# A change to a kernel

A Trainium2 kernel in raw Bass. Each change is traced through the code before it is run; then its result is given, and at the end why.

## The inputs

From the reference program:

~~~python
D_MODEL = 1024
BATCH = 1
SEQ = 1024
DEPTH = 1
ATTN_HEADS = 8
ATTN_HEAD_DIM = 64
ATTN_V_DIM = 2 * ATTN_HEAD_DIM
ATTN_WIDTH = ATTN_HEADS * 2 * ATTN_HEAD_DIM
Q_BLOCK = 128
CONV_WIDTH = 512
CONV_K = 3
POOL_WINDOWS = (2, 4, 8, 16)
POOL_GROUP = 128
POOL_WIDTH = POOL_GROUP * len(POOL_WINDOWS)
N_BRANCH = 3
D_FF = -(-8 * D_MODEL // (3 * 256)) * 256
EPS = 1e-6
OFF_Q = 0
OFF_K = OFF_Q + ATTN_WIDTH
OFF_V = OFF_K + ATTN_WIDTH
OFF_CB = OFF_V + ATTN_WIDTH
OFF_CC = OFF_CB + CONV_WIDTH
OFF_CH = OFF_CC + CONV_WIDTH
OFF_POOL = OFF_CH + CONV_WIDTH
OFF_GATE = OFF_POOL + POOL_WIDTH
IN_COLS = OFF_GATE + N_BRANCH * D_MODEL
kernel_name = "hybrid_diffattn_conv_pool_gated"
_drawn_inputs = setup_inputs
def setup_inputs(seed: int = 0) -> dict:
    key = jax.random.key(seed)
    ks = jax.random.split(key, 24)
    f32 = jnp.float32
    nrm = lambda k, shape, fan_in: jax.random.normal(k, shape, f32) * fan_in ** -0.5
    gain = lambda k, shape: 1.0 + 0.02 * jax.random.normal(k, shape, f32)
    L, D = DEPTH, D_MODEL
    return {
        "x": jax.random.normal(ks[0], (BATCH, SEQ, D), f32),
        "g_pre_mix": gain(ks[1], (L, D)),
        "w_in": nrm(ks[2], (L, D, IN_COLS), D),
        "b_gate": 0.02 * jax.random.normal(ks[3], (L, N_BRANCH * D), f32),
        "lambda_q1": 0.1 * jax.random.normal(ks[4], (L, ATTN_HEAD_DIM), f32),
        "lambda_k1": 0.1 * jax.random.normal(ks[5], (L, ATTN_HEAD_DIM), f32),
        "lambda_q2": 0.1 * jax.random.normal(ks[6], (L, ATTN_HEAD_DIM), f32),
        "lambda_k2": 0.1 * jax.random.normal(ks[7], (L, ATTN_HEAD_DIM), f32),
        "subln_g": gain(ks[8], (L, ATTN_V_DIM)),
        "w_attn_proj": nrm(ks[9], (L, ATTN_WIDTH, D), ATTN_WIDTH),
        "conv_w": nrm(ks[10], (L, CONV_K, CONV_WIDTH), CONV_K),
        "w_conv_proj": nrm(ks[11], (L, CONV_WIDTH, D), CONV_WIDTH),
        "pool_w": nrm(ks[12], (L, len(POOL_WINDOWS), POOL_GROUP, POOL_GROUP), POOL_GROUP),
        "pool_scale": 1.0 + 0.1 * jax.random.normal(ks[13], (L, POOL_WIDTH), f32),
        "w_pool_proj": nrm(ks[14], (L, POOL_WIDTH, D), POOL_WIDTH),
        "w_out": nrm(ks[15], (L, D, D), D),
        "g_post_mix": gain(ks[16], (L, D)),
        "g_pre_ffn": gain(ks[17], (L, D)),
        "w_gate_up": nrm(ks[18], (L, D, 2 * D_FF), D),
        "w_down": nrm(ks[19], (L, D_FF, D), D_FF),
        "g_post_ffn": gain(ks[20], (L, D)),
    }
def setup_inputs(seed=0):
    import zlib
    import numpy as np
    out = dict(_drawn_inputs(seed))
    spreads = {}
    factors = {'b_gate': 8.0,
     'lambda_k1': 4.161,
     'lambda_q2': 4.429,
     'subln_g': 6.254,
     'g_post_mix': 3.472,
     'g_pre_ffn': 3.462,
     'g_post_ffn': 18.538,
     'pool_scale': 2.692}
    for name, (base, spread) in spreads.items():
        noise = np.random.default_rng([zlib.crc32(name.encode()), seed]).standard_normal(out[name].shape)
        drawn = base * np.exp(spread * noise) if base else spread * noise
        out[name] = __import__('jax').numpy.asarray(drawn.astype(out[name].dtype))
    for name, factor in factors.items():
        out[name] = (out[name] * factor).astype(out[name].dtype)
    return out
~~~

## The kernel

This version passes the check below. Parts that the changes do not touch are left out, as marked.

~~~python
import math
from contextlib import ExitStack, contextmanager
import concourse.bass as bass
from concourse import mybir
F32 = mybir.dt.float32
F32R = mybir.dt.float32r
BF16 = mybir.dt.bfloat16
ALU = mybir.AluOpType
ACT = mybir.ActivationFunctionType
AX_X = mybir.AxisListType.X
P = 128
HALF = 512
# ... lines 13 to 15 left out
HH, LL = 0, 1
PASSES = ((HH, HH), (HH, LL), (LL, HH))
class Count:
    def __init__(self):
        self.first, self.step, self.turn = 0, 0, 0
    def at(self, plus=0):
        v = self.first + plus
        return self.turn * self.step + v if self.step else v
    def slot(self, ring, plus=0):
        assert self.step % ring == 0
        return (self.first + plus) % ring
    def rounds(self, ring, plus=0):
        v = (self.first + plus) // ring
        return self.turn * (self.step // ring) + v if self.step else v
    def next(self, by=1):
        self.first += by
@contextmanager
def turns(eng, n, advance):
    before = {c: c.first for c in advance}
# ... lines 35 to 41 left out
def wait_for(eng, sem, value):
    if not isinstance(value, int) or value > 0:
        eng.wait_ge(sem, value)
def wait_apart(eng, passed, sem, value):
    wait_for(eng, sem, value)
    if not isinstance(value, int):
        eng.sem_inc(passed, 1)
def build(nc, x, g_pre_mix, w_in, b_gate, lambda_q1, lambda_k1, lambda_q2, lambda_k2, subln_g,
          w_attn_proj, conv_w, w_conv_proj, pool_w, pool_scale, w_pool_proj, w_out, g_post_mix,
          g_pre_ffn, w_gate_up, w_down, g_post_ffn, out):
    _, S, D = x.shape
# ... lines 53 to 57 left out
    KT = D // P
# ... lines 59 to 70 left out
    with ctx:
        def sem(name):
            return ctx.enter_context(nc.semaphore(name))
# ... lines 74 to 78 left out
        RRAW = RF + 32768
        RRING = RRAW + 8192
        RT = RRING + 16384
        RM = RT + 4096
        RC = RM + 4 * 4096 + 32
        consts_at = [RC]
        def at(name, shape, dt, offset):
            return nc.alloc_sbuf_tensor_at(name, shape, dt, offset=offset)
# ... lines 87 to 94 left out
        hf = at("hf", [P, 2, 2, 2, S], F32R, R1 + 32768)
        w_v = at("w_v", [P, 2, KT, D], F32R, R2)
# ... lines 97 to 110 left out
        hn = at("hn", [P, 2, KT, S], F32R, R2)
# ... lines 112 to 119 left out
        y_row = at("y_row", [P, 2, HV], F32, RF + 28672)
        junk_o = at("junk_o", [P, HV], F32, RF + 28672 + 1024)
        u_lo = at("u_lo", [P, HV], F32, RF + 28672 + 1536)
        u_row = at("u_row", [P, 2, HV], F32, RF + 28672 + 2048)
# ... lines 124 to 129 stand in the diff
        gate = at("gate", [P, 2, S], F32, RM)
        gated = at("gated", [P, 2, HALF], F32, RM + 8192)
        conv_c = at("conv_c", [P, S], F32, RM)
        conv_in = at("conv_in", [P, 2 + S], F32, RM + 4096)
# ... lines 134 to 139 left out
        silu = at("silu", [P, S], F32, RM)
        hf_raw = at("hf_raw", [P, S], F32, RM + 4096)
# ... lines 142 to 167 left out
        ps = ctx.enter_context(nc.psum_tensor("ps", [P, 8, 512], F32))
        TB = (4, 5)
        U_BANK, PROJ_BANK = 6, 7
        def proj_bank(first, part):
            return (U_BANK, PROJ_BANK)[part % 2] if first else PROJ_BANK
        v_dram = nc.dram_tensor("v_scratch", (S, D), F32).ap()
        y_dram = nc.dram_tensor("y_scratch", (HEADS, P, 2 * S), F32).ap()
        x1_dram = nc.dram_tensor("x1_scratch", (S, D), F32).ap()
        raw_landed = [sem(f"raw_landed{i}") for i in range(2)]
        first_landed = [sem(f"first_landed{i}") for i in range(KT // 2)]
        w_hi, w_lo = sem("w_hi"), sem("w_lo")
        groups_done = sem("groups_done")
        evacuated = [sem(f"evacuated{i}") for i in range(4)]
        tr_done = [sem(f"tr_done{i}") for i in range(2)]
        tr_free = [sem(f"tr_free{i}") for i in range(2)]
        tr_hi = sem("tr_hi")
        ident_ready, half_ready, mask_ready = sem("ident_ready"), sem("half_ready"), sem("mask_ready")
# ... lines 185 to 190 left out
        sp_passed, act_passed, pool_passed = sem("sp_passed"), sem("act_passed"), sem("pool_passed")
# ... lines 192 to 209 left out
        hf_hi, hf_lo = sem("hf_hi"), sem("hf_lo")
        sum_zero = sem("sum_zero")
        out_ready = sem("out_ready")
        out_stored = sem("out_stored")
        x1_landed = sem("x1_landed")
        C_ORDER = [((0, 0), (0, 1), (1, 0), (1, 1))] * (KT // 2 - 1) + [((0, 0), (1, 0), (0, 1), (1, 1))]
        def v_part(m):
            return slice(2 * (m % 4), 2 * (m % 4) + 2), slice(HALF * (m // 4), HALF * (m // 4) + HALF)
        def wait_evacuated(eng, g, plus=0):
            eng.wait_ge(evacuated[g.slot(4, plus)], g.rounds(4, plus + 4))
        block = ctx.enter_context(nc.Block())
        @block.sync
        def _(sp):
            n = Count()
            def load(src, cols=P, early=False):
                slot = n.slot(2)
                if not early:
                    wait_apart(sp, sp_passed, w_lo, n.at(-1))
                dst = raw[:, slot, :]
                if cols:
                    dst = dst.rearrange("p (k c) -> p k c", c=cols)[:, 0:src.shape[1], :]
                sp.dma_start(dst, src).then_inc(raw_landed[slot], 16)
                n.next()
            def tile_of(w, first, cols=P):
                return w[0].rearrange("(k p) c -> p k c", p=P)[:, :, bass.ds(first, cols)]
            def v_tile(m):
                k, c = v_part(m)
                return w_in[0, 0:D, OFF_V + c.start:OFF_V + c.stop].rearrange("(k p) c -> p k c", p=P)[:, k, :]
            for m in range(KT // 2):
                sp.dma_start(raw_first[:, m, :].rearrange("p (k c) -> p k c", c=HALF), v_tile(m))\
                    .then_inc(first_landed[m], 16)
            n.next(KT // 2)
            for m in range(KT // 2, KT):
                load(v_tile(m), cols=HALF, early=m < KT // 2 + 2)
            for h in range(2):
                load(tile_of(w_in, OFF_K + P * h))
                load(tile_of(w_in, OFF_Q + P * h))
            with turns(sp, (HEADS - 2) // 2, {n: 4}) as it:
                for j in range(2):
                    load(tile_of(w_in, it * (2 * P) + (OFF_K + P * (2 + j))))
                    load(tile_of(w_in, it * (2 * P) + (OFF_Q + P * (2 + j))))
            with turns(sp, KT // 2, {n: 2}) as it:
                for j in range(2):
                    load(tile_of(w_in, it * (2 * P) + (OFF_GATE + P * j)))
            with turns(sp, KT // 2, {n: 2}) as it:
                for j in range(2):
                    load(tile_of(w_attn_proj, it * (2 * P) + P * j))
            for c in range(4):
                load(tile_of(w_in, OFF_POOL + P * c))
                if c == 0:
                    load(pool_w[0].rearrange("g c d -> c g d"))
            for c in range(CT):
                for off in (OFF_CC, OFF_CH, OFF_CB):
                    load(tile_of(w_in, off + P * c))
            with turns(sp, KT // 4, {n: 6}) as it:
                for j in range(2):
                    for i in range(2):
                        load(tile_of(w_in, it * (4 * P) + (OFF_GATE + D + P * (2 * j + i))))
                    load(tile_of(w_conv_proj, it * (4 * P) + 2 * P * j, 2 * P), 2 * P)
            with turns(sp, KT // 2, {n: 2}) as it:
                for j in range(2):
                    load(tile_of(w_in, it * (2 * P) + (OFF_GATE + 2 * D + P * j)))
            load(tile_of(w_pool_proj, 0, 2 * P), 2 * P)
            for m2 in range(KT // 2):
                if m2 < KT // 2 - 1:
                    load(tile_of(w_pool_proj, 2 * P * (m2 + 1), 2 * P), 2 * P)
                for i in range(2):
                    load(tile_of(w_out, P * (2 * m2 + i)))
            def ffn_chunk(c, last=False):
                load(tile_of(w_gate_up, c * (2 * P) + FF))
                load(tile_of(w_gate_up, c * (2 * P) + P))
                load(tile_of(w_gate_up, c * (2 * P) + (P + FF)))
                if not last:
                    load(tile_of(w_gate_up, (c + 1) * (2 * P)))
                for f in range(2):
                    load(w_down[0, bass.ds(c * (2 * P) + P * f, P), :], 0)
            load(tile_of(w_gate_up, 0))
            ffn_chunk(0)
            with turns(sp, (FC - 3) // 2, {n: 12}) as it:
                ffn_chunk(it * 2 + 1)
                ffn_chunk(it * 2 + 2)
            ffn_chunk(FC - 2)
            ffn_chunk(FC - 1, last=True)
            for i in range(TT):
                sp.wait_ge(out_ready, i + 1)
                sp.dma_start(out[0, P * i:P * (i + 1), :], out_t[:, i, :]).then_inc(out_stored, 16)
            sp.wait_ge(out_stored, 16 * TT)
        @block.gpsimd
        def _(pool):
# ... lines 299 to 382 left out
            def head(par, h, first=False, last=False):
# ... lines 384 to 387 left out
                for i in range(TT):
# ... lines 389 to 392 left out
                    if i == 7 and not first:
                        pool.wait_ge(y_stored[1 - par], heads_out.rounds(2, 1) * 16)
# ... lines 395 to 409 left out
            pool.wait_ge(groups_done, 2 * TT + 4 * (KT - 1))
# ... lines 411 to 419 left out
            def residual(b, i, last=False):
# ... lines 421 to 426 left out
                if not last:
                    pool.wait_ge(x1_stored[b], tile.rounds(2, 2) * 16)
# ... lines 429 to 441 left out
            pool.wait_ge(groups_done, GROUPS - 2 * TT)
# ... lines 443 to 451 left out
        def _(act):
            n, r, g, p = Count(), Count(), Count(), Count()
            tr = [Count(), Count()]
            junk = ps[:, 6:8, :].rearrange("p a b -> p (a b)")
            def copy(dst, src, **kw):
                return act.activation(dst, src, ACT.Copy, **kw)
            def split(dst, elems=1024, cols=0, free=None):
                slot = n.slot(2)
                act.wait_ge(raw_landed[slot], n.rounds(2, 2 - KT // 2) * 16)
                if free:
                    wait_for(act, *free)
                src = raw[:, slot, 0:elems]
                copy(dst, src.rearrange("p (k c) -> p k c", c=cols) if cols else src).then_inc(w_hi, 1)
                n.next()
            def split_ring(free):
                split(ring[:, r.slot(2), HH, :], free=free)
                r.next()
            def split_next():
                split_ring((groups_done, g.at()))
            def transposed_hi(b, dst, blocks=4):
                wait_apart(act, act_passed, tr_done[b], tr[b].at(1))
                copy(dst, ps[:, TB[b], 0:P * blocks].rearrange("p (k t) -> p k t", t=P)).then_inc(tr_hi, 1)
# ... lines 474 to 483 left out
            def x_hi(i):
                for b in range(2):
                    transposed_hi(b, xn[:, HH, 4 * b:4 * b + 4, P * i:P * (i + 1)])
            act.dma_start(x_tile[:, 0, :], x[0, 0:P, :]).then_inc(x_first[0], 16)
            act.dma_start(g_pre_mix_b[:, :], g_pre_mix[0, :].partition_broadcast(P)).then_inc(g1_landed, 16)
            square_x(0)
            for m in range(KT):
                k, c = v_part(m)
                if m < KT // 2:
                    act.wait_ge(first_landed[m], 16)
                    copy(w_v[:, HH, k, c], raw_first[:, m, :].rearrange("p (k c) -> p k c", c=HALF)).then_inc(w_hi, 1)
                    n.next()
                else:
                    split(w_v[:, HH, k, c], cols=HALF)
                if m == 1:
                    act.dma_start(x_tile[:, 1, :], x[0, P:2 * P, :]).then_inc(x_first[1], 16)
                if m == 2:
                    x_hi(0)
                if m == 3:
                    square_x(1)
            for i in range(TT):
                if i + 1 < TT:
                    x_hi(i + 1)
                if i + 2 < TT:
                    square_x(i + 2)
                if i in (3, 5):
                    split_ring(None)
                if i == 3:
                    act.wait_ge(lam_dots, 2)
                    act.activation(lam_exp[:, :], lam_dot[:, :], ACT.Exp).then_inc(lam_exps, 1)
                for half in range(2):
                    act.wait_ge(groups_done, g.at(1))
                    wait_for(act, v_stored[2 * (i % 2) + half], 16 * (i // 2))
                    copy(v_out[:, i % 2, half, :], ps[:, g.slot(4), :]).then_inc(evacuated[g.slot(4)], 1)
                    g.next()
            t, heads_in, heads_out = Count(), Count(), Count()
            def proj_hi_of(par, which, half, first=False):
                act.wait_ge(proj_done, p.at(1))
                copy((kt, qt)[which][:, par, HH, HALF * half:HALF * (half + 1)], ps[:, proj_bank(first, half), :],
                     scale=(1.0, HD ** -0.5)[which]).then_inc(proj_hi, 1)
                p.next()
            def raw_gates(which, half):
                act.wait_ge(proj_done, p.at(1))
                copy(gates_raw[:, which, HALF * half:HALF * (half + 1)], ps[:, PROJ_BANK, :]).then_inc(proj_lo, 1)
# ... lines 528 to 535 left out
            def sigmoid_half(dst, bias_col):
                wait_apart(act, act_passed, groups_done, g.at(1))
                act.activation(dst, ps[:, g.slot(4), :], ACT.Sigmoid, bias=bias_col)\
                    .then_inc(evacuated[g.slot(4)], 1)
# ... lines 540 to 546 left out
            def exps(i, c):
# ... lines 548 to 550 left out
                act.activation(e_t[:, i % 2, c, 0:w],
                               ps[:, 2 * c:2 * c + 2, :].rearrange("p a b -> p (a b)")[:, 0:w], ACT.Exp,
                               bias=neg_max[:, i % 2, c:c + 1], accum_out=sums[:, i % 4, c:c + 1])\
                    .then_inc(exp_done, 1)
            def take_u_lo(i):
                act.wait_ge(pv_done, t.at(-1))
                wait_for(act, u_ready, t.at(-2))
                copy(u_lo[:, :], ps[:, U_BANK, HV:2 * HV]).then_inc(u_lo_ready, 1)
# ... lines 559 to 570 left out
            def split_v(par):
                act.wait_ge(v_landed, heads_in.at(1) * 16)
                wait_for(act, pv_done, heads_in.at(-1) * TT)
                copy(vh[:, par, HH], v_raw[:, :, :]).then_inc(v_hi, 1)
# ... lines 575 to 639 left out
            def take(dst):
                act.wait_ge(groups_done, g.at(1))
                copy(dst, ps[:, g.slot(4), :]).then_inc(evacuated[g.slot(4)], 1)
                g.next()
            def pool_out(c):
                for half in range(2):
                    act.wait_ge(groups_done, g.at(1))
# ... lines 647 to 649 left out
            for c in range(4):
                if c == 0:
                    split(w_pool[:, HH].rearrange("p g c -> p (g c)"), elems=512, free=(groups_done, g.at()))
                split_next()
# ... lines 654 to 659 left out
                copy(dh[:, HH, :], d_raw[:, :]).then_inc(d_hi, 1)
            for c in range(CT):
                split_next()
# ... lines 663 to 666 left out
                split_next()
# ... lines 668 to 670 left out
                split_next()
                for half in range(2):
                    wait_evacuated(act, g)
                    s = slice(HALF * half, HALF * (half + 1))
                    copy(yc[:, HH, c, s], y_raw[:, s]).then_inc(yc_hi, 1)
                    g.next()
            with turns(act, KT // 4, {n: 6, r: 6, g: 16}) as it:
                for j in range(2):
                    for i in range(2):
                        split_next()
# ... lines 681 to 683 left out
                    split_next()
                    g.next(4)
            with turns(act, KT // 2, {n: 2, r: 2, g: 4}) as it:
                for j in range(2):
                    split_next()
                    sigmoid(tokens(gate_c, it * 2 + j), bias_g[:, bass.ds(it * 2 + (2 * KT + j), 1)])
            for m2 in range(KT // 2):
                if m2 < KT // 2 - 1:
                    split_next()
                for m in (2 * m2, 2 * m2 + 1):
# ... lines 694 to 701 stand in the diff
            def hn_hi(i):
                for b in range(2):
                    transposed_hi(b, hn[:, HH, 4 * b:4 * b + 4, bass.ds(i * P, P)])
            def residual(b, i, first=False, last=False):
                if not last:
                    merged_hi(i + 1)
                act.wait_ge(groups_done, g.at(2))
                bank = g.slot(4)
                wait_for(act, x1_squared, tile.at())
                act.activation(junk, ps[:, bank:bank + 2, :].rearrange("p a b -> p (a b)"), ACT.Square,
                               accum_out=ssq[:, b, 1:2]).then_inc(squared, 1)
                g.next(2)
                if not first:
                    hn_hi(i - 1)
                act.wait_ge(x1_ready, tile.at(1))
                act.wait_ge(squared, tile.at(TT + 1))
# ... lines 718 to 724 stand in the diff
                residual(1, it * 2 + 1)
                residual(0, it * 2 + 2)
# ... lines 727 to 752 stand in the diff
                    g.next(16)
            ffn_chunk(1)
            g.next(16)
            ffn_chunk(0, last=True)
# ... lines 757 to 765 left out
        def _(dve):
# ... lines 767 to 773 left out
            def lo(dst, src, hi):
                return dve.tensor_tensor(dst, src, hi.bitcast(F32), ALU.subtract)
            def split(buf, elems=1024, cols=0):
                slot = n.slot(2)
                dve.wait_ge(w_hi, n.at(1))
                src = raw[:, slot, 0:elems]
                lo(buf(LL), src.rearrange("p (k c) -> p k c", c=cols) if cols else src, buf(HH)).then_inc(w_lo, 1)
                n.next()
            def split_next():
                slot = r.slot(2)
                split(lambda s: ring[:, slot, s, :])
                r.next()
            def transposed_lo(b, buf, blocks=4):
                dve.wait_ge(tr_hi, trs.at(1))
                lo(buf(LL), ps[:, TB[b], 0:P * blocks].rearrange("p (k t) -> p k t", t=P), buf(HH))\
                    .then_inc(tr_free[b], 1)
                trs.next()
            def x_rows(i):
                dve.wait_ge(rstd_ready, i + 1)
                wait_for(dve, tr_done[1], i - 1)
                dve.scalar_tensor_tensor(xs_tile[:, i % 2, :], x_tile[:, i % 2, :], rstd[:, i % 2, 0:1],
                                         g_pre_mix_b[:, :], ALU.mult, ALU.mult).then_inc(rows_ready, 1)
            def x_lo(i):
                for b in range(2):
                    transposed_lo(b, lambda s: xn[:, s, 4 * b:4 * b + 4, P * i:P * (i + 1)])
            for m in range(KT):
                k, c = v_part(m)
                if m < KT // 2:
                    dve.wait_ge(w_hi, n.at(1))
                    lo(w_v[:, LL, k, c], raw_first[:, m, :].rearrange("p (k c) -> p k c", c=HALF), w_v[:, HH, k, c])\
                        .then_inc(w_lo, 1)
                    n.next()
                else:
                    split(lambda s: w_v[:, s, k, c], cols=HALF)
                if m == 0:
                    dve.wait_ge(g1_landed, 16)
                    x_rows(0)
                if m == 2:
                    x_lo(0)
                if m == 4:
                    x_rows(1)
            for i in range(TT):
# ... lines 816 to 819 left out
                if i in (3, 5):
                    split_next()
                if i == 2:
                    dve.wait_ge(lam_landed, 16 * 5)
                    for j in range(2):
                        did(dve.tensor_tensor(lam_in[:, 2 * j, :], lam_in[:, 2 * j, :], lam_in[:, 2 * j + 1, :],
                                              ALU.mult))
                        dve.tensor_reduce(lam_dot[:, j:j + 1], lam_in[:, 2 * j, :], AX_X, ALU.add)\
                            .then_inc(lam_dots, 1)
                if i == 4:
# ... lines 830 to 832 left out
                    did(dve.tensor_scalar(g_sub[:, :], g_sub[:, :], 1.0 - LAMBDA_INIT, None, ALU.mult))
                g.next(2)
            t = Count()
            def proj_lo_of(par, which, half, first=False):
                dve.wait_ge(proj_hi, p.at(1))
                buf, s = (kt, qt)[which], slice(HALF * half, HALF * (half + 1))
                dve.scalar_tensor_tensor(buf[:, par, LL, s], ps[:, proj_bank(first, half), :], (1.0, HD ** -0.5)[which],
                                         buf[:, par, HH, s].bitcast(F32), ALU.mult, ALU.subtract)\
# ... lines 841 to 843 left out
            def split_v(par):
                dve.wait_ge(v_hi, heads_in.at(1))
                lo(vh[:, par, LL], v_raw[:, :, :], vh[:, par, HH]).then_inc(v_lo, 1)
                heads_in.next()
            def difference(i):
# ... lines 849 to 851 left out
                did(dve.tensor_scalar(d_scale[:, b:b + 1], sums[:, s, 0:1], rsums[:, s, 1:2], neg_lam[:, :],
                                      ALU.mult, ALU.mult))
                dve.scalar_tensor_tensor(diff[:, b, 0:w], e_t[:, b, 1, 0:w], d_scale[:, b:b + 1],
                                         e_t[:, b, 0, 0:w], ALU.mult, ALU.add).then_inc(diff_ready, 1)
# ... lines 856 to 865 left out
            def sum_u(i):
                dve.wait_ge(u_lo_ready, t.at(-1))
                dve.tensor_tensor(u_row[:, i % 2, :], ps[:, U_BANK, 0:HV], u_lo[:, :], ALU.add).then_inc(u_ready, 1)
# ... lines 869 to 921 left out
            with turns(dve, KT // 2, {n: 2, r: 2, g: 4}) as it:
                for j in range(2):
                    split_next()
                    for half in range(2):
                        dve.wait_ge(groups_done, g.at(1))
                        m = merged[:, bass.ds(it * 2 + j, 1), HALF * half:HALF * (half + 1)]\
                            .rearrange("p a t -> p (a t)")
                        dve.tensor_tensor(m, m, ps[:, g.slot(4), :], ALU.mult).then_inc(evacuated[g.slot(4)], 1)
                        g.next()
            def pool_d(c):
# ... lines 932 to 942 left out
                dve.scalar_tensor_tensor(d_raw[:, w:S], src[:, 16 + w:16 + S], 1.0 / w, u_pad[:, 16 + w:16 + S],
                                         ALU.mult, ALU.subtract).then_inc(d_ready, 1)
                dve.tensor_tensor(d_raw[:, 0:w], first_w[:, 0:w], u_pad[:, 16:16 + w], ALU.subtract)\
                    .then_inc(d_ready, 1)
            def pool_out(c):
                for half in range(2):
                    dve.wait_ge(yp_hi, 2 * c + half + 1)
                    s = slice(HALF * half, HALF * (half + 1))
                    dve.scalar_tensor_tensor(yp[:, LL, c, s], ps[:, g.slot(4), :], scale_p[:, c:c + 1],
                                             yp[:, HH, c, s].bitcast(F32), ALU.mult, ALU.subtract)\
                        .then_inc(evacuated[g.slot(4)], 1)
# ... lines 954 to 956 left out
            for c in range(4):
# ... lines 958 to 965 left out
                lo(dh[:, LL, :], d_raw[:, :], dh[:, HH, :]).then_inc(d_lo, 1)
            for c in range(CT):
# ... lines 968 to 970 left out
                for half in range(2):
                    wait_evacuated(dve, g, -2)
                    dve.wait_ge(groups_done, g.at(1))
                    dve.tensor_tensor(conv_in[:, 2 + HALF * half:2 + HALF * (half + 1)], ps[:, g.slot(4), :],
                                      conv_c[:, HALF * half:HALF * (half + 1)], ALU.mult)\
                        .then_inc(evacuated[g.slot(4)], 1)
# ... lines 977 to 986 left out
                for half in range(2):
                    dve.wait_ge(groups_done, g.at(1))
                    wait_for(dve, yc_hi, 2 * c)
                    s = slice(HALF * half, HALF * (half + 1))
                    dve.tensor_tensor(y_raw[:, s], ps[:, g.slot(4), :], conv_sum[:, s], ALU.mult)\
                        .then_inc(evacuated[g.slot(4)], 1)
                    g.next()
                for half in range(2):
                    dve.wait_ge(yc_hi, 2 * c + half + 1)
                    s = slice(HALF * half, HALF * (half + 1))
                    lo(yc[:, LL, c, s], y_raw[:, s], yc[:, HH, c, s]).then_inc(yc_lo, 1)
            with turns(dve, KT // 4, {n: 6, r: 6, g: 16}) as it:
                for j in range(2):
# ... lines 1000 to 1003 left out
                    for i in range(2):
                        for half in range(2):
                            dve.wait_ge(groups_done, g.at(1))
                            bank = g.slot(4)
                            s = slice(HALF * half, HALF * (half + 1))
                            dve.tensor_tensor(gated[:, half, :], gate[:, i, s], ps[:, bank, :], ALU.mult)\
                                .then_inc(evacuated[bank], 1)
# ... lines 1011 to 1014 left out
            def merged_lo(i):
                slot = r.slot(2)
                dve.wait_ge(m_hi, r.at(1 - m_first))
                lo(ring[:, slot, LL, :].rearrange("p (k t) -> p k t", t=P), merged[:, :, bass.ds(i * P, P)],
                   ring[:, slot, HH, :].rearrange("p (k t) -> p k t", t=P)).then_inc(m_lo, 1)
# ... lines 1020 to 1024 left out
            for m2 in range(KT // 2):
                if m2 < KT // 2 - 1:
                    split_next()
                for j, (m1, half) in enumerate(C_ORDER[m2]):
                    if j in (1, 2):
                        k = 2 * m2 + j - 1
                        split(lambda s: w_o[:, s, :, P * k:P * (k + 1)], cols=P)
# ... lines 1032 to 1034 left out
                    dve.wait_ge(groups_done, g.at(1))
                    m, s = 2 * m2 + m1, slice(HALF * half, HALF * (half + 1))
                    dve.tensor_tensor(gate_c[:, m, s], gate_c[:, m, s], ps[:, g.slot(4), :], ALU.mult)\
                        .then_inc(evacuated[g.slot(4)], 1)
# ... lines 1039 to 1043 left out
            def hn_lo(i):
                for b in range(2):
                    transposed_lo(b, lambda s: hn[:, s, 4 * b:4 * b + 4, bass.ds(i * P, P)])
            def residual(b, i, first=False, last=False):
# ... lines 1048 to 1052 left out
                for half in range(2):
                    s = slice(HALF * half, HALF * (half + 1))
                    dve.scalar_tensor_tensor(row[:, s], ps[:, g.slot(4), :], rstd[:, b, 1:2], g_post_mix_b[:, s],
                                             ALU.mult, ALU.mult).then_inc(evacuated[g.slot(4)], 1)
# ... lines 1057 to 1059 left out
                dve.wait_ge(x_landed[b], tile.rounds(2, TT) * 16)
# ... lines 1061 to 1065 left out
                dve.scalar_tensor_tensor(row[:, :], x1[:, b, :], rstd[:, b, 2:3], g_pre_ffn_b[:, :],
                                         ALU.mult, ALU.mult).then_inc(hn_rows, 1)
                tile.next()
            tr_first = TT + HEADS * (TT + TT // 2)
            dve.wait_ge(g2_landed, 32)
            residual(0, 0, first=True)
            with turns(dve, (TT - 2) // 2, {r: 2, g: 4, tile: 2, trs: 4}) as it:
                residual(1, it * 2 + 1)
                residual(0, it * 2 + 2)
            split_next()
# ... lines 1076 to 1102 stand in the diff
                        dve.wait_ge(groups_done, g.at(1))
# ... lines 1104 to 1110 stand in the diff
                    ffn_chunk(par)
                    add_down()
            ffn_chunk(1)
            add_down()
            ffn_chunk(0, last=True)
            def finish(i):
                b = i % 2
                dve.wait_ge(rstd_ready, 3 * TT + i + 1)
                did(dve.scalar_tensor_tensor(ff_sum[:, i, :], ff_sum[:, i, :], rstd[:, b, 3:4], g_post_ffn_b[:, :],
                                             ALU.mult, ALU.mult))
                dve.tensor_tensor(out_t[:, i, :], x1_again[:, i, :], ff_sum[:, i, :], ALU.add)\
                    .then_inc(out_ready, 1)
            for i in range(TT):
                for half in range(2):
                    dve.wait_ge(groups_done, g.at(1))
                    f = ff_sum[:, i, HALF * half:HALF * (half + 1)]
                    dve.tensor_tensor(f, f, ps[:, g.slot(4), :], ALU.add).then_inc(evacuated[g.slot(4)], 1)
# ... lines 1128 to 1134 left out
        @block.tensor
        def _(pe):
            n, r, g, p = Count(), Count(), Count(), Count()
            tr = [Count(), Count()]
# ... lines 1139 to 1150 stand in the diff
                last.then_inc(groups_done, 1)
                g.next()
            def transpose_rows(b, src, blocks=4):
                wait_for(pe, tr_free[b], tr[b].at())
                for k in range(blocks):
                    last = pe.transpose(ps[:, TB[b], P * k:P * (k + 1)], src[:, P * k:P * (k + 1)], ident[:, :])
                last.then_inc(tr_done[b], 1)
                tr[b].next()
            def job(moving, cols=P, blocks=KT, order=None):
                job_weights()
                slot = r.slot(2)
                w = ring[:, slot].rearrange("p s (k c) -> p s k c", c=cols)
                for m, half in order or [(m, half) for m in range(cols // P) for half in range(2)]:
                    group((w[:, a, k, P * m:P * (m + 1)], moving[:, b, k, HALF * half:HALF * (half + 1)])
                          for k in range(blocks) for a, b in PASSES)
                r.next()
            def half_job(moving, half):
                if half == 0:
                    job_weights()
                slot = r.slot(2)
                group((ring[:, slot, a, P * k:P * (k + 1)], moving[:, b, k, HALF * half:HALF * (half + 1)])
                      for k in range(KT) for a, b in PASSES)
                if half == 1:
                    r.next()
# ... lines 1175 to 1180 left out
            for i in range(TT):
# ... lines 1182 to 1185 left out
                for half in range(2):
                    if (i, half) == (0, 1):
                        x_transposed(1)
                    group(((xn[:, a, k, P * i:P * (i + 1)], w_v[:, b, k, HALF * half:HALF * (half + 1)])
                           for k in range(KT) for a, b in PASSES), weights=4 * half if i == 0 else None)
# ... lines 1191 to 1229 left out
            def weighted_values(par, i, newer):
# ... lines 1231 to 1233 left out
                for b in range(i // 4 + 1):
                    pe.wait_ge(tr_free[b], tr[b].at(-newer[b]))
# ... lines 1236 to 1245 left out
            def step_of(par, i, lag=0, first=False, last=False):
# ... lines 1247 to 1252 left out
                newer = (0, 0)
                if lag < 2 and not (first and i < 1):
                    before = (i - 1) % TT
                    diff_transposed(before)
                    newer = (1, before // 4)
# ... lines 1258 to 1296 left out
            def pool_group(c):
                pe.wait_ge(d_lo, c + 1)
                for half in range(2):
                    group((w_pool[:, a, c, :], dh[:, b, HALF * half:HALF * (half + 1)]) for a, b in PASSES)
            for c in range(4):
                job(xn)
# ... lines 1303 to 1306 left out
            for c in range(CT):
                job(xn)
                job(xn)
                if c == 0:
                    pool_group(3)
                job(xn)
            with turns(pe, KT // 4, {n: 6, r: 6, g: 16}):
                for j in range(2):
                    job(xn)
                    job(xn)
                    pe.wait_ge(yc_lo, 2 * CT)
                    job(yc, 2 * P, CT)
            with turns(pe, KT // 2, {n: 2, r: 2, g: 4}):
                for j in range(2):
                    job(xn)
            for m2 in range(KT // 2):
                job(yp, 2 * P, CT, C_ORDER[m2])
                n.next((0, 2, 2, 4)[m2])
            tile = Count()
            def mix():
                pe.wait_ge(m_lo, tile.at(1))
                slot = r.slot(2)
                for half in range(2):
                    group((ring[:, slot, a, P * k:P * (k + 1)], w_o[:, b, k, HALF * half:HALF * (half + 1)])
                          for k in range(KT) for a, b in PASSES)
                r.next()
                tile.next()
            def hn_transposed():
                pe.wait_ge(hn_rows, tile.at(-1))
                for b in range(2):
                    transpose_rows(b, row[:, HALF * b:HALF * (b + 1)])
            pe.wait_ge(w_lo, n.at())
            mix()
            with turns(pe, (TT - 2) // 2, {r: 2, g: 4, tile: 2, tr[0]: 2, tr[1]: 2}):
                for j in range(2):
                    mix()
                    hn_transposed()
# ... lines 1344 to 1361 stand in the diff
                f, (a, b) = k // 3, PASSES[k % 3]
                return pe.matmul(ps[:, bank, :], hf[:, par, a, f, P * i:P * (i + 1)],
                                 w_d[:, par, b, f, HALF * half:HALF * (half + 1)], start=start, stop=stop)
            def down(pars, newer, first=0):
                pe.wait_ge(w_lo, n.at(-newer))
                pe.wait_ge(hf_lo, u.at(-4 if newer else 0))
                for i in range(first, TT):
                    for half in range(2):
                        group((hf[:, par, a, f, P * i:P * (i + 1)], w_d[:, par, b, f, HALF * half:HALF * (half + 1)])
                              for par in pars for f in range(2) for a, b in PASSES)
            ffn_chunk(first=True)
            with turns(pe, (FC - 3) // 2, {n: 12, r: 8, g: 48, u: 8}):
                for par in (1, 0):
                    ffn_chunk()
                    down((1 - par,), 3)
            ffn_chunk()
            down((0,), 3)
            ffn_chunk()
# ... lines 1380 to 1384 left out
            pe.wait_ge(w_lo, n.at())
            pe.wait_ge(hf_lo, u.at())
            for j in range(4):
                for k in range(6):
                    last = down_part(0, j // 2, j % 2, k, g.slot(4), stop=k == 5)
                last.then_inc(groups_done, 1)
# ... lines 1391 to 1412 left out
~~~

## The check

Each version is built for the chip and then run in the instruction-level simulator with its race detector on. The run must end, and the outputs must be finite and agree with the reference within bounds. A version can fail by a data race, a semaphore race, a deadlock, NaN or inf, wrong values, a read of memory that it has not written, or a refusal by the build. The simulator fills memory that was never written with NaN and refuses most reads of bytes that still belong to an earlier tile. The race detector takes semaphore waits and drains, with what follows from them, as order. Queue order serves between TensorE's matmuls and transposes, except in the row-tile case below; on another engine it does not order a compute instruction's write after an earlier compute instruction's read, whatever the distance. It also counts as data races, when nothing orders them, two engines on one PSUM bank and 32-partition quadrant, reads included; two matmuls from different row tiles of one tiling mode into one bank and quadrant; and two Pool instructions in which different Q7 cores both read or both write the same 16 partitions, the cores being counted from each operand's start partition. A wait on an engine's compute instruction covers its earlier compute instructions. Most reads of SBUF or PSUM bytes last written under another tensor's name are refused, padding included.

## Change 1, to the kernel above

~~~diff
--- before.py
+++ after.py
@@ -124,6 +124,7 @@
         merged = at("merged", [P, KT, S], F32, RF)
         w_d = at("w_d", [P, 2, 2, 2, D], F32R, RF)
         raw_first = at("raw_first", [P, KT // 2, 1024], F32, RM)
+        raw_last = at("raw_last", [P, 2, 1024], F32, RRING)
         raw = at("raw", [P, 2, 1024], F32, RRAW)
         ring = at("ring", [P, 2, 2, 1024], F32R, RRING)
         y_out = at("y_out", [P, 2, 2, S], F32R, RM)
@@ -694,8 +695,8 @@
                     split(w_o[:, HH, :, P * m:P * (m + 1)], cols=P, free=(groups_done, g.at()))
                 g.next(4)
             tile = Count()
-            def merged_hi(i):
-                wait_apart(act, act_passed, groups_done, g.at())
+            def merged_hi(i, newer=0):
+                wait_apart(act, act_passed, groups_done, g.at(-newer))
                 copy(ring[:, r.slot(2), HH, :].rearrange("p (k t) -> p k t", t=P),
                      merged[:, :, bass.ds(i * P, P)]).then_inc(m_hi, 1)
                 r.next()
@@ -718,7 +719,7 @@
                 act.activation(junk, x1[:, b, :], ACT.Square, accum_out=ssq[:, b, 2:3]).then_inc(x1_squared, 1)
                 tile.next()
             act.wait_ge(merged_ready, 2 * KT - 2)
-            merged_hi(0)
+            merged_hi(0, newer=4)
             act.wait_ge(merged_ready, 2 * KT)
             residual(0, 0, first=True)
             with turns(act, (TT - 2) // 2, {r: 2, g: 4, tile: 2, tr[0]: 2, tr[1]: 2}) as it:
@@ -727,26 +728,37 @@
             split_next()
             residual(1, TT - 1, last=True)
             hn_hi(TT - 1)
-            def ffn_chunk(par, last=False):
+            def silu_half(half):
+                act.wait_ge(groups_done, g.at(1))
+                act.activation(silu[:, HALF * half:HALF * (half + 1)], ps[:, g.slot(4), :], ACT.Silu)\
+                    .then_inc(evacuated[g.slot(4)], 1)
+                g.next()
+            def take_hf(par, f, half):
+                wait_evacuated(act, g)
+                s = slice(HALF * half, HALF * (half + 1))
+                copy(hf[:, par, HH, f, s], hf_raw[:, s]).then_inc(hf_hi, 1)
+                g.next()
+            def ffn_chunk(par, first=False, last=False):
                 for f in range(2):
                     split_next()
                     for half in range(2):
                         wait_evacuated(act, g, half - 2)
+                    if first and f == 0:
+                        for half in range(2):
+                            silu_half(half)
+                            if half == 1:
+                                split_next()
+                            take_hf(par, f, half)
+                        continue
                     for half in range(2):
-                        act.wait_ge(groups_done, g.at(1))
-                        act.activation(silu[:, HALF * half:HALF * (half + 1)], ps[:, g.slot(4), :], ACT.Silu)\
-                            .then_inc(evacuated[g.slot(4)], 1)
-                        g.next()
+                        silu_half(half)
                     if f == 0 or not last:
                         split_next()
                     for half in range(2):
-                        wait_evacuated(act, g)
-                        s = slice(HALF * half, HALF * (half + 1))
-                        copy(hf[:, par, HH, f, s], hf_raw[:, s]).then_inc(hf_hi, 1)
-                        g.next()
-                for f in range(2):
-                    split(w_d[:, par, HH, f, :], free=(groups_done, g.at()))
-            ffn_chunk(0)
+                        if f == 1:
+                            split(w_d[:, par, HH, half, :], free=(groups_done, g.at()))
+                        take_hf(par, f, half)
+            ffn_chunk(0, first=True)
             with turns(act, (FC - 3) // 2, {n: 12, r: 8, g: 48}):
                 for par in (1, 0):
                     ffn_chunk(par)
@@ -1076,27 +1088,36 @@
             residual(1, TT - 1, last=True)
             hn_lo(TT - 1)
             u = Count()
-            def ffn_chunk(par, last=False):
+            def hidden(half, newer):
+                wait_evacuated(dve, g, -newer)
+                dve.wait_ge(groups_done, g.at(1))
+                wait_for(dve, hf_hi, u.at(half - 1))
+                s = slice(HALF * half, HALF * (half + 1))
+                dve.tensor_tensor(hf_raw[:, s], silu[:, s], ps[:, g.slot(4), :], ALU.mult)\
+                    .then_inc(evacuated[g.slot(4)], 1)
+                g.next()
+            def ffn_chunk(par, first=False, last=False):
                 for f in range(2):
                     split_next()
-                    g.next(2)
-                    if f == 0 or not last:
-                        split_next()
-                    for half in range(2):
-                        wait_evacuated(dve, g, -2)
-                        dve.wait_ge(groups_done, g.at(1))
-                        wait_for(dve, hf_hi, u.at(half - 1))
-                        s = slice(HALF * half, HALF * (half + 1))
-                        dve.tensor_tensor(hf_raw[:, s], silu[:, s], ps[:, g.slot(4), :], ALU.mult)\
-                            .then_inc(evacuated[g.slot(4)], 1)
-                        g.next()
+                    if first and f == 0:
+                        for half in range(2):
+                            g.next()
+                            if half == 1:
+                                split_next()
+                            hidden(half, 1)
+                    else:
+                        g.next(2)
+                        if f == 0 or not last:
+                            split_next()
+                        for half in range(2):
+                            if f == 1:
+                                split(lambda s: w_d[:, par, s, half, :])
+                            hidden(half, 2)
                     for half in range(2):
                         dve.wait_ge(hf_hi, u.at(half + 1))
                         s = slice(HALF * half, HALF * (half + 1))
                         lo(hf[:, par, LL, f, s], hf_raw[:, s], hf[:, par, HH, f, s]).then_inc(hf_lo, 1)
                     u.next(2)
-                for f in range(2):
-                    split(lambda s: w_d[:, par, s, f, :])
             def add_down():
                 for i in range(TT):
                     for half in range(2):
@@ -1104,7 +1125,7 @@
                         f = ff_sum[:, i, HALF * half:HALF * (half + 1)]
                         dve.tensor_tensor(f, f, ps[:, g.slot(4), :], ALU.add).then_inc(evacuated[g.slot(4)], 1)
                         g.next()
-            ffn_chunk(0)
+            ffn_chunk(0, first=True)
             dve.wait_ge(sum_zero, TT)
             with turns(dve, (FC - 3) // 2, {n: 12, r: 8, g: 48, u: 8}):
                 for par in (1, 0):
@@ -1139,12 +1160,14 @@
             def job_weights():
                 pe.wait_ge(w_lo, n.at(1))
                 n.next()
-            def group(operands, weights=None):
+            def group(operands, weights=None, midway=None):
                 bank = g.slot(4)
                 if g.first >= 4:
                     wait_evacuated(pe, g, -4)
                 pairs = list(operands)
                 for i, (lhs, rhs) in enumerate(pairs):
+                    if midway and i == len(pairs) // 2:
+                        midway()
                     if weights is not None and i % (2 * len(PASSES)) == 0:
                         pe.wait_ge(w_lo, weights + i // (2 * len(PASSES)) + 1)
                     last = pe.matmul(ps[:, bank, :], lhs, rhs, start=i == 0, stop=i == len(pairs) - 1)
@@ -1344,18 +1367,25 @@
             mix()
             hn_transposed()
             tile.next()
-            half_job(hn, 0)
-            hn_transposed()
+            def gate_or_up(up, half, midway=None):
+                if half == 0:
+                    job_weights()
+                group(((ring[:, r.slot(2, up), a, P * k:P * (k + 1)], hn[:, b, k, HALF * half:HALF * (half + 1)])
+                       for k in range(KT) for a, b in PASSES), midway=midway)
+            gate_or_up(0, 0)
+            gate_or_up(1, 0, midway=hn_transposed)
             for b in range(2):
                 pe.wait_ge(tr_free[b], tr[b].at())
+            gate_or_up(0, 1)
+            gate_or_up(1, 1)
+            r.next(2)
             u = Count()
             def ffn_chunk(first=False):
-                if first:
-                    half_job(hn, 1)
-                else:
+                if not first:
                     job(hn)
                     n.next(2)
-                for _ in range(3):
+                    job(hn)
+                for _ in range(2):
                     job(hn)
                 u.next(4)
             def down_part(par, i, half, k, bank, start=False, stop=False):
~~~

### Trace

1. The hunks in diff order.
- Names: `raw_last`, `[P, 2, 1024]` F32 at `RRING`, on the same bytes as `ring`.
- ACT `merged_hi(i, newer=0)`: the wait becomes `g.at(-newer)`, and the first call passes 4. Touches `ring`, `m_hi`, `groups_done`.
- ACT `ffn_chunk`: `silu_half` and `take_hf` are factored out. The first chunk interleaves silu and take for f = 0, and the `w_d` splits move in front of the takes of f = 1. Touches `silu`, `hf`, `w_hi`, `hf_hi`, `evacuated`.
- DVE `ffn_chunk`: the same reordering, with `hidden(half, newer)`. Touches `hf_raw`, `w_lo`, `hf_lo`.
- PE `group`: gains a `midway` callback.
- PE start of the FFN: gate half 0, up half 0 with `hn_transposed` midway, the `tr_free` waits, gate half 1, up half 1. Touches `ring` slots, TB banks 4 and 5, `tr_done`, `w_lo`, `hn_rows`.

2. `raw_last`. Does an allocation over `ring` change any bytes? No printed line reads or writes it, and the printed layout already overlays regions, for instance `merged` and `w_d`, both at `RF`. It does nothing.

3. `merged_hi(0, newer=4)`. Could it overwrite a ring slot that TensorE still reads? ACT splits one ring job ahead: in the m2 loop its three `split_next` calls prepare `w_pool_proj` tiles 1, 2 and 3. Call the four jobs J0 to J3. `merged_hi(0)` takes the slot after J3, which is the slot of J2. `g.next(4)` runs once per m2, so `g.at()` counts all groups through J3 and `g.at(-4)` those through J2. The slot is therefore free when `wait_apart(act, act_passed, groups_done, g.at(-newer))` passes. The value is a plain integer here, so `act_passed` is not incremented. The data of `merged` is still covered by `act.wait_ge(merged_ready, 2 * KT - 2)`: the last `C_ORDER` puts both half-0 groups first. This place holds.

4. Load order against the new ACT order. SP loads gate0, then in `ffn_chunk(0)` up0, gate1, up1, the next gate, wd0, wd1. ACT splits gate0 at the bare `split_next()` before `residual(1, TT - 1, last=True)`. In the first chunk it then splits up0 at the top of f = 0, gate1 after `silu_half(1)`, up1 at the top of f = 1, the next gate after the silus, and wd0 and wd1 ahead of the two takes. The sequences agree. DVE has the same order, its `w_d` splits coming before each `hidden`.

5. Interleaved banks in the first chunk. Call the first FFN group G. TensorE issues gate h0 = G, up h0 = G+1, gate h1 = G+2, up h1 = G+3. ACT's `silu_half(0)` consumes G and `take_hf` waits for the evacuation of G+1; `silu_half(1)` consumes G+2. DVE's `g.next()` then `hidden(half, 1)` consumes G+1 and G+3, waiting for the evacuations of G and G+2. The gate1 split waits for G+3 groups done, which includes gate h1, the last reader of gate0's slot. The numbering is consistent.

6. TensorE waits in the new start. `gate_or_up(0, 0)` calls `job_weights()`: `pe.wait_ge(w_lo, n.at(1))`. Let X be the weights before the FFN; `pe.wait_ge(w_lo, n.at())` before the first mix had waited for X, and the advances `(0, 2, 2, 4)[m2]` with four jobs account for all twelve loads of that stage. So gate0 needs `w_lo` at X+1 and `gate_or_up(1, 0, midway=hn_transposed)` needs X+2, before its `group` is entered at all.

7. Which row does `hn_transposed` handle there? After the first mix, the loop makes six mixes and six transposes, rows 0 to 5. The mix after it is number 8, and its transpose waits for `hn_rows` 7, row 6. `tile.next()` follows, so the midway call waits for `hn_rows` 8 and transposes row 7, the last. Nothing earlier raises `tr_done` for row 7.

8. Who raises `w_lo` to X+2, and when? It needs ACT's split of up0, then DVE's. ACT's queue is `split_next()` (gate0), `residual(1, TT - 1, last=True)`, `hn_hi(TT - 1)`, then `ffn_chunk(0, first=True)`, whose first line splits up0. Might the earlier `split_next()` already be up0? ACT's loads before it end at `w_out`, since `merged_hi` takes ring slots but no loads, so its next load is gate0. Nor does `residual`, printed in full, contain a weight split.

9. What does `hn_hi(TT - 1)` wait for? `transposed_hi` has `wait_apart(act, act_passed, tr_done[b], tr[b].at(1))`, with `dst` in row 7. ACT's residual for row 7 called `hn_hi(6)`, so rows 0 to 6 are used up and this wait needs the eighth FFN transpose on bank `TB[0]`. That transpose is the midway one.

10. The cycle is closed. TensorE stands at `w_lo` ≥ X+2, ahead of the group holding the transpose. ACT stands at `tr_done[0]` for row 7, ahead of the up0 split that raises `w_hi`. DVE stands in `hn_lo(TT - 1)` at `dve.wait_ge(tr_hi, trs.at(1))`, also ahead of its up0 split. The Trainium skill's PSUM page states that ScalarE and VectorE queues are strict FIFO, and every wait here is in program order on its own engine, so none can pass its neighbour. Earlier the transpose stood between gate half 0 and the next weights wait, so gate0 alone sufficed.

11. Could another engine release it? `w_lo` is raised by DVE after `w_hi`, and `tr_done` only by `transpose_rows` on TensorE. SP can land up0 in `raw`, which nobody splits. Not on any schedule.

12. Remaining places, briefly. `hn` half 1 is read after the `tr_free` waits that follow the midway call, which would order it. `silu` rewrites at f = 1 follow `take_hf`, which waited on DVE's read. These do not come into play before the stop.

13. Weighing. No data race or wrong count was found ahead of the FFN start; the loosened `merged_hi(0)` wait is exact. The circular wait between TensorE's up0 weights and ACT's row-7 transpose is certain on every schedule and is met first. The forecast is that the kernel stops there with TensorE, ACT and DVE waiting for one another.

Verdict before the run: it deadlocks (chance of passing: 3 in 100).

### Result

The version deadlocked.

~~~text
DeadlockException: Deadlock detected!
simulate(): machine quiescent with 18 timeline(s) still parked — deadlock:
  core 0 I-10118: parked on SemWait { wait: SyncWait { sync_type: semaphore, id: 107, ant_name: Some("w_lo"), wait_mode: sem_ge_imm, wait_value: Some(91), wait_reg: None }, receive_overhead_ns: 12 }
  core 0 I-1301: parked on SemWait { wait: SyncWait { sync_type: semaphore, id: 115, ant_name: Some("tr_free0"), wait_mode: sem_ge_imm, wait_value: Some(80), wait_reg: None }, receive_overhead_ns: 35 }
  core 0 I-3090: parked on SemWait { wait: SyncWait { sync_type: semaphore, id: 113, ant_name: Some("tr_done0"), wait_mode: sem_ge_imm, wait_value: Some(80), wait_reg: None }, receive_overhead_ns: 8 }
[cut]
~~~

## Trying a fix

Step 10 found it: `w_lo` 91 is X+2, TensorE's wait for up0, and `tr_done0` 80 is ACT's in `hn_hi(TT - 1)`; the owner of `tr_free0` 80 is cut. Both engines must split up0 before row 7's transposed copies, keeping the midway transpose.

~~~diff
--- before.py
+++ after.py
@@ -728,4 +728,5 @@
             split_next()
             residual(1, TT - 1, last=True)
+            split_next()
             hn_hi(TT - 1)
             def silu_half(half):
@@ -741,5 +742,6 @@
             def ffn_chunk(par, first=False, last=False):
                 for f in range(2):
-                    split_next()
+                    if not (first and f == 0):
+                        split_next()
                     for half in range(2):
                         wait_evacuated(act, g, half - 2)
@@ -1087,4 +1089,5 @@
             split_next()
             residual(1, TT - 1, last=True)
+            split_next()
             hn_lo(TT - 1)
             u = Count()
@@ -1099,5 +1102,6 @@
             def ffn_chunk(par, first=False, last=False):
                 for f in range(2):
-                    split_next()
+                    if not (first and f == 0):
+                        split_next()
                     if first and f == 0:
                         for half in range(2):
~~~

up0 is now split after `residual(1, TT - 1, last=True)`, where `g.at()` already counts the eighth mix, the last reader of that ring slot. Its load needs only `w_lo` 89, so 91 arrives without row 7's transpose. Load, ring and group counts stay the same, since the first chunk skips that split. What remains is a race in the reordered first chunk or in left-out overlays that the deadlock hid; the printed waits cover the ones recounted, so a pass is likely. Chance of passing: 85 in 100.

The patched version passed the check.

The patched version passed, so the cycle is gone and the simulator found no second fault behind it; it was not run on a chip. The patch cures the fault and gives up neither the midway transpose nor the new chunk order. The ACT and DVE hunks were tested only together. In the cause, "the owner of `tr_free0` 80 is cut" is false: that entry is printed and names no engine. No printed line needs another repair.

## Why change 1 failed

The rule that decides the case is that no engine passes a wait ahead of it in its own program, so a wait may not depend, directly or through the waits of other engines, on work that stands behind that same wait in its engine's program. Before the change, the row-7 transpose stood ahead of TensorE's wait for up0, so ACT and DVE could finish row 7 first and split up0 afterwards.

A chip would hang too: the waits are real semaphore waits, and the Trainium skill's debugging page lists unsatisfiable waits as a cause of hangs. On a chip it was not run.

The trace in hindsight. Steps 6 to 10 decided it, and they hold. Counting SP's loads puts X at 89. Step 8's reading, that ACT's `split_next()` before the last residual is gate0, agrees with that count.

Step 3's count for `merged_hi(0, newer=4)` and step 5's bank numbering rest on the printed code. The patched version leaves those lines as change 1 wrote them, and its pass agrees with both steps. Step 7's row count also holds: the midway call needs `hn_rows` 8.

To carry over. When work that one engine must produce is moved inside a group behind a new weights wait, list what the engines supplying those weights wait for before they supply them. If the moved work is among it, directly or through a further wait, the kernel deadlocks.
